# Expert weight streaming in finer pieces, and a final normalisation shared between the Vector and GpSimd engines

A Trainium2 kernel in raw Bass, reviewed for correctness before it was run.

## The reference

~~~python
import jax, jax.numpy as jnp
from jax import lax
import numpy as np
D_MODEL = 1024
BATCH = 1
SEQ = 256
DEPTH = 1
CONV_WIDTH = D_MODEL
CONV_K = 3
RWKV_HEAD = 64
RWKV_HEADS = D_MODEL // RWKV_HEAD
RWKV_WIDTH = RWKV_HEADS * RWKV_HEAD
DECAY_LORA = 64
AAA_LORA = 64
GATE_LORA = 160
N_EXPERTS = 32
TOP_K = 4
D_FF = D_MODEL
SWIGLU_ALPHA = 1.702
SWIGLU_LIMIT = 7.0
MOE_BLOCK = 256
NORM_EPS = 1e-5
GN_EPS = 64e-5
CONV_COLS = 3 * CONV_WIDTH
RWKV_COLS = 3 * RWKV_WIDTH + DECAY_LORA + AAA_LORA + GATE_LORA
GATE_COLS = 2 * D_MODEL
PROJ_COLS = CONV_COLS + RWKV_COLS + GATE_COLS
kernel_name = "hybrid_conv_rwkv7_moe_block"
def rmsnorm(x, g):
    xf = x.astype(jnp.float32)
    y = xf * lax.rsqrt(jnp.mean(xf * xf, axis=-1, keepdims=True) + NORM_EPS)
    return (y * g.astype(jnp.float32)).astype(x.dtype)
def short_conv_mixer(p, conv_w):
    gb, gc, xin = jnp.split(p, 3, axis=-1)
    u = gc * xin
    s = u.shape[1]
    up = jnp.pad(u, ((0, 0), (CONV_K - 1, 0), (0, 0)))
    conv = sum(conv_w[j] * up[:, j:j + s] for j in range(CONV_K))
    return gb * conv
def rwkv7_time_mix(p, mu, w0, w2, a0, a2, g2, k_k, k_a, r_k, ln_g, ln_b):
    f32 = jnp.float32
    bsz, s, _ = p.shape
    p = p.astype(f32)
    p_prev = jnp.pad(p, ((0, 0), (1, 0), (0, 0)))[:, :-1]
    p = p + (p_prev - p) * mu
    r, k, v, wd, ad, gd = jnp.split(
        p, [RWKV_WIDTH, 2 * RWKV_WIDTH, 3 * RWKV_WIDTH,
            3 * RWKV_WIDTH + DECAY_LORA, 3 * RWKV_WIDTH + DECAY_LORA + AAA_LORA], axis=-1)
    w = -jax.nn.softplus(-(w0 + jnp.tanh(wd) @ w2)) - 0.5
    decay = jnp.exp(-jnp.exp(w))
    a = jax.nn.sigmoid(a0 + ad @ a2)
    g = jax.nn.sigmoid(gd) @ g2
    heads = lambda t: t.reshape(bsz, s, RWKV_HEADS, RWKV_HEAD)
    kk = heads(k * k_k)
    kk = kk / jnp.maximum(jnp.sqrt(jnp.sum(kk * kk, axis=-1, keepdims=True)), 1e-12)
    k = k * (1.0 + (a - 1.0) * k_a)
    r_h, k_h, v_h, w_h, a_h = heads(r), heads(k), heads(v), heads(decay), heads(a)
    def step(state, inp):
        r_t, w_t, k_t, v_t, kk_t, a_t = inp
        sa = jnp.einsum('bhij,bhj->bhi', state, kk_t)
        state = (state * w_t[:, :, None, :]
                 + jnp.einsum('bhi,bhj->bhij', -sa, kk_t * a_t)
                 + jnp.einsum('bhi,bhj->bhij', v_t, k_t))
        return state, jnp.einsum('bhij,bhj->bhi', state, r_t)
    xs = tuple(jnp.moveaxis(t, 1, 0) for t in (r_h, w_h, k_h, v_h, kk, a_h))
    s0 = jnp.zeros((bsz, RWKV_HEADS, RWKV_HEAD, RWKV_HEAD), f32)
    _, y = lax.scan(step, s0, xs)
    y = jnp.moveaxis(y, 0, 1)
    mean = jnp.mean(y, axis=-1, keepdims=True)
    var = jnp.mean(jnp.square(y - mean), axis=-1, keepdims=True)
    y = ((y - mean) * lax.rsqrt(var + GN_EPS)).reshape(bsz, s, RWKV_WIDTH) * ln_g + ln_b
    bonus = (jnp.sum(r_h * k_h * r_k, axis=-1, keepdims=True) * v_h).reshape(bsz, s, RWKV_WIDTH)
    return (y + bonus) * g
def clamped_swiglu(u):
    glu, lin = jnp.split(u, 2, axis=-1)
    glu = jnp.minimum(glu, SWIGLU_LIMIT)
    lin = jnp.clip(lin, -SWIGLU_LIMIT, SWIGLU_LIMIT)
    return glu * jax.nn.sigmoid(SWIGLU_ALPHA * glu) * (lin + 1.0)
def moe_ffn(h, router_w, router_b, w1, b1, w2, b2):
    t, d = h.shape
    logits = (h @ router_w + router_b).astype(jnp.float32)
    top_val, top_idx = lax.top_k(logits, TOP_K)
    gates = jax.nn.softmax(top_val, axis=-1).astype(h.dtype)
    n_assign = t * TOP_K
    flat_e = top_idx.reshape(-1)
    order = jnp.argsort(flat_e)
    sorted_e = flat_e[order]
    counts = jnp.bincount(flat_e, length=N_EXPERTS).astype(jnp.int32)
    padded = (counts + MOE_BLOCK - 1) // MOE_BLOCK * MOE_BLOCK
    start = jnp.cumsum(counts) - counts
    padded_end = jnp.cumsum(padded)
    padded_start = padded_end - padded
    slot_sorted = (padded_start[sorted_e] + jnp.arange(n_assign, dtype=jnp.int32) - start[sorted_e]).astype(jnp.int32)
    slot = jnp.zeros((n_assign,), jnp.int32).at[order].set(slot_sorted)
    n_blocks = -(-n_assign // MOE_BLOCK) + N_EXPERTS
    n_slots = n_blocks * MOE_BLOCK
    slot_token = jnp.full((n_slots,), t, jnp.int32).at[slot].set(
        jnp.arange(n_assign, dtype=jnp.int32) // TOP_K)
    block_expert = jnp.minimum(
        jnp.searchsorted(padded_end, jnp.arange(n_blocks, dtype=jnp.int32) * MOE_BLOCK, side='right'),
        N_EXPERTS - 1)
    h_pad = jnp.concatenate([h, jnp.zeros((1, d), h.dtype)], axis=0)
    xb = h_pad[slot_token].reshape(n_blocks, MOE_BLOCK, d)
    def expert_block(args):
        xblk, e = args
        u = xblk @ w1[e] + b1[e]
        return clamped_swiglu(u) @ w2[e] + b2[e]
    yb = lax.map(expert_block, (xb, block_expert)).reshape(n_slots, d)
    return jnp.einsum('tkd,tk->td', yb[slot].reshape(t, TOP_K, d), gates)
def setup_inputs(seed: int = 0) -> dict:
    key = jax.random.key(seed)
    ks = jax.random.split(key, 24)
    L = DEPTH
    nrm = lambda k, shape, scale: jax.random.normal(k, shape, jnp.float32) * scale
    return {
        "x": nrm(ks[0], (BATCH, SEQ, D_MODEL), 1.0),
        "norm_mix_g": 1.0 + nrm(ks[1], (L, D_MODEL), 0.02),
        "w_in": nrm(ks[2], (L, D_MODEL, PROJ_COLS), D_MODEL ** -0.5),
        "conv_w": nrm(ks[3], (L, CONV_K, CONV_WIDTH), CONV_K ** -0.5),
        "shift_mu": jax.random.uniform(ks[4], (L, RWKV_COLS), jnp.float32),
        "decay_w0": jax.random.uniform(ks[5], (L, RWKV_WIDTH), jnp.float32, minval=-6.0, maxval=-1.0),
        "decay_w2": nrm(ks[6], (L, DECAY_LORA, RWKV_WIDTH), 0.1 * DECAY_LORA ** -0.5),
        "iclr_a0": nrm(ks[7], (L, RWKV_WIDTH), 0.5),
        "iclr_a2": nrm(ks[8], (L, AAA_LORA, RWKV_WIDTH), 0.1 * AAA_LORA ** -0.5),
        "gate_g2": nrm(ks[9], (L, GATE_LORA, RWKV_WIDTH), GATE_LORA ** -0.5),
        "k_k": 0.85 + nrm(ks[10], (L, RWKV_WIDTH), 0.02),
        "k_a": 1.0 + nrm(ks[11], (L, RWKV_WIDTH), 0.02),
        "r_k": nrm(ks[12], (L, RWKV_HEADS, RWKV_HEAD), 0.1),
        "ln_x_g": 1.0 + nrm(ks[13], (L, RWKV_WIDTH), 0.02),
        "ln_x_b": nrm(ks[14], (L, RWKV_WIDTH), 0.01),
        "w_out": nrm(ks[15], (L, D_MODEL, D_MODEL), D_MODEL ** -0.5),
        "norm_ffn_g": 1.0 + nrm(ks[16], (L, D_MODEL), 0.02),
        "router_w": nrm(ks[17], (L, D_MODEL, N_EXPERTS), D_MODEL ** -0.5),
        "router_b": nrm(ks[18], (L, N_EXPERTS), 0.01),
        "exp_w1": nrm(ks[19], (L, N_EXPERTS, D_MODEL, 2 * D_FF), D_MODEL ** -0.5),
        "exp_b1": nrm(ks[20], (L, N_EXPERTS, 2 * D_FF), 0.01),
        "exp_w2": nrm(ks[21], (L, N_EXPERTS, D_FF, D_MODEL), D_FF ** -0.5),
        "exp_b2": nrm(ks[22], (L, N_EXPERTS, D_MODEL), 0.01),
        "norm_final_g": 1.0 + nrm(ks[23], (D_MODEL,), 0.02),
    }
def reference(x, norm_mix_g, w_in, conv_w, shift_mu, decay_w0, decay_w2, iclr_a0, iclr_a2,
              gate_g2, k_k, k_a, r_k, ln_x_g, ln_x_b, w_out, norm_ffn_g, router_w, router_b,
              exp_w1, exp_b1, exp_w2, exp_b2, norm_final_g):
    bsz, s, d = x.shape
    h = x
    for l in range(DEPTH):
        xn = rmsnorm(h, norm_mix_g[l])
        p = xn @ w_in[l]
        p_conv, p_rwkv, p_gate = jnp.split(p, [CONV_COLS, CONV_COLS + RWKV_COLS], axis=-1)
        y_conv = short_conv_mixer(p_conv, conv_w[l])
        y_rwkv = rwkv7_time_mix(p_rwkv, shift_mu[l], decay_w0[l], decay_w2[l], iclr_a0[l],
                                iclr_a2[l], gate_g2[l], k_k[l], k_a[l], r_k[l],
                                ln_x_g[l], ln_x_b[l]).astype(h.dtype)
        gate_conv, gate_rwkv = jnp.split(jax.nn.sigmoid(p_gate), 2, axis=-1)
        h = h + (gate_conv * y_conv + gate_rwkv * y_rwkv) @ w_out[l]
        hn = rmsnorm(h, norm_ffn_g[l]).reshape(bsz * s, d)
        h = h + moe_ffn(hn, router_w[l], router_b[l], exp_w1[l], exp_b1[l],
                        exp_w2[l], exp_b2[l]).reshape(bsz, s, d)
    return rmsnorm(h, norm_final_g)
_drawn_inputs = setup_inputs
def setup_inputs(seed=0):
    import zlib
    import numpy as np
    out = dict(_drawn_inputs(seed))
    spreads = {}
    factors = {'decay_w2': 8.0,
     'k_k': 3.589,
     'k_a': 4.402,
     'ln_x_g': 3.316,
     'ln_x_b': 5.148,
     'exp_b1': 8.0,
     'exp_b2': 8.0,
     'norm_final_g': 2.9}
    for name, (base, spread) in spreads.items():
        noise = np.random.default_rng([zlib.crc32(name.encode()), seed]).standard_normal(out[name].shape)
        drawn = base * np.exp(spread * noise) if base else spread * noise
        out[name] = __import__('jax').numpy.asarray(drawn.astype(out[name].dtype))
    for name, factor in factors.items():
        out[name] = (out[name] * factor).astype(out[name].dtype)
    return out
~~~

## The kernel before

This version passed the check below.

Parts that the change does not touch are left out, as marked.

~~~python
from contextlib import ExitStack
import numpy as np
import concourse.bass as bass
from concourse import mybir
ALU = mybir.AluOpType
ACT = mybir.ActivationFunctionType
F32 = mybir.dt.float32
BF16 = mybir.dt.bfloat16
I32 = mybir.dt.int32
U32 = mybir.dt.uint32
AX_X = mybir.AxisListType.X
P = 128
T = 256
D = 1024
TT = T // P
KT = D // P
HEAD = 64
E = 32
TOP = 4
CAP = 64
NORM_EPS, GN_EPS = 1e-5, 64e-5
ALPHA, LIMIT = 1.702, 7.0
KAPPA = float(np.exp(-0.5))
FAR = 1.0e4
COL_GB, COL_GC, COL_XIN = 0, D, 2 * D
COL_R, COL_K, COL_V = 3 * D, 4 * D, 5 * D
COL_LORA = 6 * D
LORA = 288
COL_GATE_CONV = COL_LORA + LORA
COL_GATE_RWKV = COL_GATE_CONV + D
CHUNK = 512
NCH = T // HEAD
CONSTS = [("ident", P), ("above", P), ("head_ones", P), ("ones", P), ("slot", P), ("expert", E), ("pick", E),
# ... lines 34 to 39 left out
NCONST = _n
PARAMS = [("norm_mix_g", 8), ("mu_r", 8), ("mu_k", 8), ("mu_v", 8), ("mu_lora", 3), ("w0", 8), ("a0", 8),
# ... lines 42 to 46 left out
NPAR = _n
# ... lines 48 to 60 left out
def build(nc, x, w_in, w_out, norm_ffn_g, norm_final_g, w2, a2, g2, router_w, router_b,
          exp_w1, exp_b1, exp_w2, exp_b2, params, consts, out):
    with ExitStack() as ctx:
        def sb(name, shape, dt=F32):
            return ctx.enter_context(nc.sbuf_tensor(name, shape, dt))
        def sem(name):
            return ctx.enter_context(nc.semaphore(name))
        ring = sb("ring", [P, 16, 2048])
        work = sb("work", [P, 7, 2048])
        arr = lambda t: t.rearrange("p (m t) -> p m t", m=KT)
        Kt, KK, AA, R, V, G1 = (arr(ring[:, 6 + i]) for i in range(6))
        i_XN, i_CS, i_GC, i_GB, i_SW, i_XI, i_G2, i_TMP, i_BON, i_G = range(10)
        flat = lambda i: work[:, i] if i < 7 else ring[:, 5 + i]
        XN, CS, GC, GB, SW, XI, G2, TMP, BON, G = (arr(flat(i)) for i in range(10))
        Y = SW
        cst = sb("cst", [P, NCONST])
        par = sb("par", [P, NPAR])
        inv = sb("inv", [P, 35])
        col = sb("col", [P, 64])
        spare = ring[:, 15]
        late = sb("late", [P, 400])
        hots = sb("hots", [P, TT * TOP * E])
# ... lines 83 to 85 left out
        zb, ub = left0[:, 0:KT * HEAD], left0[:, KT * HEAD:2 * KT * HEAD]
        st = sb("st", [P, 2, KT, HEAD])
        cm = sb("cm", [P, KT, NCH])
        ce = sb("ce", [P, KT, NCH])
        dec = sb("dec", [P, KT, NCH - 1])
        gn = sb("gn", [P, 2, 4, KT])
        C = lambda n, w=P: cst[:, C_AT[n]:C_AT[n] + w]
        pc = lambda n, m, h=P: par[0:h, P_AT[n] + m:P_AT[n] + m + 1]
        ps = [ctx.enter_context(nc.psum_tensor(f"ps{i}", [P, 512], F32)) for i in range(8)]
        UNIT = KT * HEAD
        unit = lambda t, i: t[:, i * UNIT:(i + 1) * UNIT]
        mE, mAK, mRK, mRB = ([unit(flat(i), c) for c in range(NCH)] for i in (i_XN, i_CS, i_TMP, i_GC))
        temps = (flat(i_GB), spare)
        mAT, mA, mA2, mL = ([unit(t, i) for t in temps] for i in range(4))
        mE1, mP, mPT = mAT, mA, mA2
        yt = [unit(flat(i_GB), i) for i in range(2)]
        sq = left1[:, 0:UNIT]
        gffn, gfin = flat(i_GB)[:, 1024:2048], flat(i_CS)[:, 0:1024]
        const_in = sem("const_in")
        x_in = [sem(f"x_in{t}") for t in range(TT)]
        b1_in = sem("b1_in")
        factors_ready = sem("factors_ready")
        y_centred = sem("y_centred")
        y_squared = sem("y_squared")
        y_var = sem("y_var")
        y_root = sem("y_root")
        y_normed = sem("y_normed")
        y_turned = sem("y_turned")
        lora_in = sem("lora_in")
        slot_in = [sem(f"slot_in{i}") for i in range(12)]
        xres_in = sem("xres_in")
        late_in = sem("late_in")
        h3_cast = sem("h3_cast")
        h3_left = sem("h3_left")
        group_in = [sem(f"group_in{i}") for i in range(4)]
        w2_half_in = [sem(f"w2_half_in{i}") for i in range(4)]
        gfin_in = sem("gfin_in")
        merged = sem("merged")
        dve_chain = sem("dve_chain")
        act_chain = sem("act_chain")
        act_rms = sem("act_rms")
        dve_rms = sem("dve_rms")
        xt_ready = sem("xt_ready")
        xn_ready = sem("xn_ready")
        blk_done = sem("blk_done")
        blk_scaled = sem("blk_scaled")
        blk_shifted = sem("blk_shifted")
        blk_copied = sem("blk_copied")
        lora_act = sem("lora_act")
        dve_step = sem("dve_step")
        pe_sum = sem("pe_sum")
        act_step = sem("act_step")
        pe_l = [sem(f"pe_l{i}") for i in range(2)]
        dve_l = [sem(f"dve_l{i}") for i in range(2)]
        act_l = [sem(f"act_l{i}") for i in range(2)]
        e1_made = [sem(f"e1_made{i}") for i in range(2)]
# ... lines 142 to 150 left out
        xt_done = sem("xt_done")
        dve_h = sem("dve_h")
        act_h = sem("act_h")
        pe_h = sem("pe_h")
# ... lines 155 to 184 left out
        NIN = len(stream)
        stream += [(w_out, 0, CHUNK), (w_out, CHUNK, CHUNK)]
        LOADS = [n % 3 for n in range(NIN)] + [0, 1]
# ... lines 188 to 197 left out
        N_SHIFT = 27
# ... lines 199 to 201 left out
        NPE, ND, NA = 21, 15, 7
# ... lines 203 to 209 left out
        GROUP = [8, 4, 12, 0]
        def group(u, j):
            return (3 * u + j) % 4
        def slot(u, k):
# ... lines 214 to 216 left out
        HB = flat(i_XN).rearrange("p (t d) -> p t d", t=TT)
        HN = flat(i_CS).rearrange("p (t d) -> p t d", t=TT)
        HNT = arr(flat(i_XI))
# ... lines 220 to 249 left out
        def _(sp):
            for t in range(TT):
                sp.dma_start(flat(i_G2)[:, t * D:(t + 1) * D], x[0, t * P:(t + 1) * P, :]).then_inc(x_in[t], 16)
            sp.dma_start(cst[:], consts).then_inc(const_in, 16)
            sp.dma_start(par[:], params).then_inc(const_in, 16)
            for n, (w, c0, width) in enumerate(stream):
                if n >= 3:
                    sp.wait_ge(blk_done, blocks_until(buffer_before(n)))
                s, _ = chunk_in(n)
                sp.dma_start(chunk(n)[:, :, 0:width],
                             w[0].rearrange("(k p) n -> p k n", p=P)[:, :, c0:c0 + width]).then_inc(s, 16)
                if n == 2:
                    sp.dma_start(flat(i_GB)[0:64, 0:D], w2[0]).then_inc(lora_in, 16)
                    sp.dma_start(flat(i_GB)[64:128, 0:D], a2[0]).then_inc(lora_in, 16)
                    sp.dma_start(flat(i_GB)[:, D:2 * D], g2[0, 0:P]).then_inc(lora_in, 16)
                    sp.dma_start(flat(i_XI)[0:32, 0:D], g2[0, P:P + 32]).then_inc(lora_in, 16)
            def load_expert(e, it, u):
                for j in range(2):
                    sp.wait_ge(w_used, it * 12 + 4 * j + 4)
                    src = exp_w1[0, bass.ds(e, 1), j * 4 * P:(j + 1) * 4 * P, :].rearrange(
                        "a (p s) n -> p (a s n)", s=4)
                    g = group(u, j)
                    dst = ring[:, GROUP[g]:GROUP[g] + 4, :].rearrange("p s n -> p (s n)")
                    sp.dma_start(dst, src).then_inc(group_in[g], 16)
                g = group(u, 2)
                for j in range(2):
                    sp.wait_ge(w_used, it * 12 + 2 * j + 10)
                    src = exp_w2[0, bass.ds(e, 1), j * 4 * P:(j + 1) * 4 * P, :].rearrange(
                        "a (p s) n -> p (a s n)", s=4)
                    dst = ring[:, GROUP[g] + 2 * j:GROUP[g] + 2 * j + 2, :].rearrange("p s n -> p (s n)")
                    sp.dma_start(dst, src).then_inc((group_in, w2_half_in)[j][g], 16)
            with sp.Fori(0, E // 4) as i:
                for u in range(4):
                    load_expert(i * 4 + u, i * 4 + u, u)
            sp.wait_ge(rounds_in, 1)
            n_rounds = sp.value_load(rounds[0:1, 0:1], min_val=1, max_val=4)
            with sp.If(n_rounds > 1):
                with sp.Fori(1, n_rounds) as r:
                    with sp.Fori(0, E // 4) as i:
                        for u in range(4):
                            load_expert(i * 4 + u, r * E + i * 4 + u, u)
            with sp.Else():
                sp.nop()
            for t in range(TT):
                sp.wait_ge(out_ready, t + 1)
                sp.dma_start(out[0, t * P:(t + 1) * P, :], HB[:, t, :]).then_inc(out_done, 16)
            sp.wait_ge(out_done, 16 * TT)
        @block.tensor
        def _(pe):
            mm = nc.tensor.matmul
            pe.wait_ge(const_in, 32)
            pe.wait_ge(xt_ready, 2)
            xs = ring[:, 11]
            for k in range(KT):
                if k >= 4:
# ... lines 305 to 359 left out
            toks = lambda c: slice(HEAD * c, HEAD * c + HEAD)
            def product(bank, lhs, rhs, opens=None, closes=None):
                for m in range(KT):
                    for q in range(2):
# ... lines 364 to 378 left out
            for pair in range(2):
                A, B = (4, 6), (5, 7)
# ... lines 381 to 422 left out
            Z, U, S_, Y_ = 0, 1, 2, 3
# ... lines 424 to 433 left out
            for c in range(NCH):
                if c:
                    pe.wait_ge(s_taken, c)
                    product(Z, heads(KK, c), state(c), False, True).then_inc(z_done, 1)
                if c >= 2:
                    turn_y(c - 2)
# ... lines 440 to 449 left out
                if c < NCH - 1:
                    product(S_, heads(AA, c), mat(ub), False, True).then_inc(s_made, 1)
                    product(Z, mat(mAK[c + 1]), heads(V, c + 1), True, False)
                product(Y_, mat(mRB[c]), mat(ub), False, True).then_inc(y_made, 1)
            pe.wait_ge(y_made, NCH)
            pe.sem_inc(w_used, 8)
            OUT = ((4, 5), (0, 1))
            def out_product(t, half, k0, n=4):
                s, v = chunk_in(NIN + half)
                pe.wait_ge(s, v)
# ... lines 460 to 463 left out
            def turn_hn(t):
                pe.wait_ge(dve_h, 2 + 2 * t)
                for k in range(KT):
                    last = nc.tensor.transpose(ps[(2, 6)[t] + k // 4][:, (k % 4) * P:(k % 4) * P + P],
# ... lines 468 to 492 left out
            route(1)
            pe.wait_ge(dve_h, 6)
            mm(ps[7][:, 0:E], C("above"), msk[:, 0, :], start=True, stop=True)
            mm(ps[7][:, E:2 * E], C("ones"), msk[:, 0, :], start=True, stop=False)
            mm(ps[7][:, E:2 * E], C("above"), msk[:, 1, :], start=False, stop=True)
            mm(ps[7][:, 2 * E:3 * E], C("ones"), msk[:, 0, :], start=True, stop=False)
            mm(ps[7][:, 2 * E:3 * E], C("ones"), msk[:, 1, :], start=False, stop=True).then_inc(pe_h, 1)
            def every_fourth(k):
                return slice(4 * P * (k // 4) + k % 4, 4 * P * (k // 4 + 1), 4)
            def gather():
                for k in range(KT):
                    for t in range(TT):
                        for s in range(3):
                            last = mm(ps[6][:, k * CAP:(k + 1) * CAP], H3[:, t, s, every_fourth(k)],
                                      sel[:, t, :], start=t + s == 0, stop=t + s == 3)
                last.then_inc(gathered, 1)
            def combine(count):
                pe.wait_ge(y_ready, count)
                for t in range(TT):
                    for half in range(2):
                        last = mm(ps[2 * t + half][:, :], gts[64 * half:64 * half + 64, t * P:(t + 1) * P],
                                  yb[64 * half:64 * half + 64, :], start=False, stop=False, skip_group_check=True)
                last.then_inc(combined, 1)
            pe.wait_ge(y_ready, 1)
            pe.wait_ge(gt_ready, 1)
            zeros = yb.bitcast(BF16)
            for i in range(4):
                last = mm(ps[i][:, :], zeros[:, 0:P], zeros[:, 0:512], start=True, stop=True)
            last.then_inc(outs_zeroed, 1)
            pe.wait_ge(sel_ready, 1)
            pe.wait_ge(h3_cast, 3 * TT)
            gather()
            def expert(r, i, u):
                it = r * E + i * 4 + u
                turn_no = r * (E // 4) + i
                pe.wait_ge(u_free, it + 1)
                pe.wait_ge(oh_ready, it + 1)
                for part in range(2):
                    for half in range(2):
                        last = mm(ps[4 + part][64 * half:64 * half + 64, :], oh[:, :],
                                  b1s[0:3 * E, part * D + half * 512:part * D + half * 512 + 512],
                                  start=True, stop=False)
                last.then_inc(b1_used, 1)
                pe.wait_ge(xe_ready, it + 1)
                for k in range(8):
                    if k % 4 == 0:
                        pe.wait_ge(group_in[group(u, k // 4)], turn_no * 48 + 16 * visits(u, k // 4))
                    for part in range(2):
                        for half in range(2):
                            last = mm(ps[4 + part][64 * half:64 * half + 64, :], xe[:, k * CAP:(k + 1) * CAP],
                                      ring[:, slot(u, k), part * D + half * 512:part * D + half * 512 + 512],
                                      start=False, stop=k == 7)
                    last.then_inc(w_used, 1)
                combine(it + 1)
                pe.wait_ge(sel_ready, it + 2)
                gather()
                pe.wait_ge(act_ready, it + 1)
                for c in range(4):
                    last = nc.tensor.transpose(ps[4][:, c * P:(c + 1) * P], actb[:, every_fourth(c)], C("ident"))
                last.then_inc(act_turned, 1)
                pe.wait_ge(gsel_ready, (it + 1) * 2)
                for t in range(TT):
                    last = nc.tensor.transpose(ps[7][:, t * P:(t + 1) * P], gsel[:, t, :], C("ident"))
                last.then_inc(gate_turned, 1)
                pe.wait_ge(gt_ready, it + 2)
                for half in range(2):
                    last = mm(ps[7][64 * half:64 * half + 64, :], oh[:, :], b2s[:, half * 512:half * 512 + 512],
                              start=True, stop=False)
                last.then_inc(b2_used, 1)
                pe.wait_ge(at_ready, it + 1)
                for j in range(4):
                    if j == 0:
                        pe.wait_ge(group_in[group(u, 2)], turn_no * 48 + 16 * visits(u, 2))
                    if j == 2:
                        pe.wait_ge(w2_half_in[group(u, 2)], turn_no * 16 + 16)
                    for i in range(2):
                        k = 2 * j + i
                        lhs = actT[:, (k % 4) * P + (k // 4) * CAP:(k % 4) * P + (k // 4) * CAP + CAP]
                        for half in range(2):
                            last = mm(ps[7][64 * half:64 * half + 64, :], lhs,
                                      ring[:, slot(u, 8 + j), i * D + half * 512:i * D + half * 512 + 512],
                                      start=False, stop=k == 7)
                    last.then_inc(w_used, 1)
            n_rounds = pe.value_load(rounds[0:1, 0:1], min_val=1, max_val=4)
            with pe.Fori(0, n_rounds) as r:
                with pe.Fori(0, E // 4) as i:
                    for u in range(4):
                        expert(r, i, u)
            combine(n_rounds * E + 1)
        @block.scalar
        def _(act):
            af = nc.scalar.activation
            for t in range(TT):
                act.wait_ge(x_in[t], 16)
                af(flat(i_SW)[:, 0:D], flat(i_G2)[:, t * D:(t + 1) * D], ACT.Square,
                   accum_out=col[:, t:t + 1]).then_inc(act_rms, 1)
                act.wait_ge(act_rms, t + 1)
            act.wait_ge(dve_rms, 1)
            af(col[:, 4:6], col[:, 2:4], ACT.Sqrt).then_inc(act_rms, 1)
            for k in range(KT):
                act.wait_ge(xt_done, k + 1)
                af(XN[:, k, :], ps[k % 4][:, 0:T], ACT.Copy, scale=pc("norm_mix_g", k)).then_inc(xn_ready, 1)
            act.wait_ge(dve_rms, 3)
            for b in range(N_SHIFT):
                h = blocks[b][2]
                act.wait_ge(blk_done, b + 1)
                af(shifted(b), ps[b % 4][0:h, 0:T], ACT.Copy, scale=inv[0:h, b:b + 1]).then_inc(blk_scaled, 1)
# ... lines 600 to 607 left out
            for kind, dst in enumerate((SW, AA, G, GC, XI, GB, G1, G2)):
                for m in range(KT):
                    act.wait_ge(blk_done, b + 1)
                    o, i = dst[:, m, :], ps[b % 4][:, 0:T]
                    if kind == 0:
                        af(o, i, ACT.Sigmoid, bias=pc("w0", m)).then_inc(blk_copied, 1)
                    elif kind == 1:
                        af(o, i, ACT.Sigmoid, bias=pc("a0", m)).then_inc(blk_copied, 1)
                    elif kind < 6:
# ... lines 617 to 620 left out
                if kind == 3:
                    act.wait_ge(dve_step, 2)
                    af(flat(i_TMP), flat(i_TMP), ACT.Sqrt).then_inc(act_step, 1)
                if kind == 4:
                    act.wait_ge(dve_step, 3)
                    af(flat(i_SW), flat(i_SW), ACT.Exp, scale=-KAPPA).then_inc(act_step, 1)
                    af(flat(i_TMP), flat(i_CS), ACT.Exp, scale=-KAPPA).then_inc(act_step, 1)
                    act.wait_ge(act_step, 3)
                    af(flat(i_CS), flat(i_CS), ACT.Exp, scale=KAPPA).then_inc(act_step, 1)
                    af(dec[:], dec[:], ACT.Exp, scale=-KAPPA).then_inc(act_step, 1)
            act.wait_ge(act_step, 5)
            af(gn[:, 0, 0, 0:1], col[:, 31:32], ACT.Sqrt).then_inc(act_step, 1)
            act.dma_start(rw, router_w[0].rearrange("(k p) e -> p k e", p=P)).then_inc(late_in, 16)
            act.dma_start(rb, router_b[0:1, :].partition_broadcast(P)).then_inc(late_in, 16)
            toks = lambda c: slice(HEAD * c, HEAD * c + HEAD)
            by_m = lambda t: t.rearrange("p (m n) -> p m n", m=KT)
            for pair in range(2):
                A, B = (4, 6), (5, 7)
# ... lines 639 to 663 left out
            def root_y(c):
                act.wait_ge(y_var, c + 1)
                af(gn[:, c % 2, 2, :], gn[:, c % 2, 1, :], ACT.Sqrt, scale=1.0 / HEAD,
                   bias=col[:, 31:32]).then_inc(y_root, 1)
            for c in range(NCH):
                take_z(c)
# ... lines 670 to 681 left out
            for t in range(TT):
                act.dma_start(HB[:, t, :], x[0, t * P:(t + 1) * P, :]).then_inc(xres_in, 16)
            square_y(NCH - 1)
            root_y(NCH - 1)
            def root_of_squares(t, src, dst, squared, ready, n, signal):
                act.wait_ge(ready, n)
                af(squared[:, t, :], HB[:, t, :], ACT.Square, accum_out=col[:, src + t:src + t + 1]).then_inc(act_chain, 1)
                squares[0] += 1
                act.wait_ge(act_chain, squares[0])
                af(col[:, dst + t:dst + t + 1], col[:, src + t:src + t + 1], ACT.Sqrt, scale=1.0 / D,
                   bias=col[:, 30:31]).then_inc(signal, 1)
            squares = [0]
            GC_rows = flat(i_GC).rearrange("p (t d) -> p t d", t=TT)
            def part(s_, t):
                if s_ == 0:
                    act.wait_ge(dve_h, 2 + 2 * t)
                else:
                    act.wait_ge(h3_left, 2 * (s_ - 1) + t + 1)
                af(H3[:, t, s_, :], HN[:, t, :] if s_ == 0 else h3tmp[t], ACT.Copy).then_inc(h3_cast, 1)
            act.wait_ge(b2_split, 6)
            for t in range(TT):
                root_of_squares(t, 8, 12, HN, dve_h, 1 + 2 * t, act_h)
                for half in range(2):
                    act.wait_ge(pe_h, 3 * t + half + 1)
                    af(HNT[:, 4 * half:4 * half + 4, t * P:(t + 1) * P],
                       ps[(2, 6)[t] + half][:, :].rearrange("p (k n) -> p k n", k=4), ACT.Copy).then_inc(act_h, 1)
                part(0, t)
            for t in range(TT):
                part(1, t)
            act.wait_ge(dve_h, 5)
            af(ge[:, :, 0:TOP], ge[:, :, 0:TOP], ACT.Exp).then_inc(act_h, 1)
            for t in range(TT):
                part(2, t)
            act.wait_ge(h3_cast, 6)
            act.dma_start(gfin, norm_final_g.partition_broadcast(P)).then_inc(gfin_in, 16)
            act.wait_ge(gathered, 1)
            af(xe, ps[6][:, :], ACT.Copy).then_inc(xe_ready, 1)
            act.wait_ge(rounds_in, 1)
            n_rounds = act.value_load(rounds[0:1, 0:1], min_val=1, max_val=4)
            with act.Fori(0, n_rounds) as r:
                with act.Fori(0, E) as e:
                    it = r * E + e
                    act.wait_ge(glu_ready, it + 1)
                    af(sig, glu, ACT.Sigmoid, scale=ALPHA).then_inc(sig_ready, 1)
                    act.wait_ge(gathered, it + 2)
                    af(xe, ps[6][:, :], ACT.Copy).then_inc(xe_ready, 1)
                    act.wait_ge(act_turned, it + 1)
                    af(actT, ps[4][:, :], ACT.Copy).then_inc(at_ready, 1)
            for t in range(TT):
                root_of_squares(t, 16, 20, GC_rows, dve_h, 8 + t, act_h)
        @block.gpsimd
        def _(pool):
            nb = 3 * E
            ptt, pcp = nc.gpsimd.tensor_tensor, nc.gpsimd.tensor_copy
            by_m = lambda t: t.rearrange("p (m n) -> p m n", m=KT)
            def first_e(pair):
                for p in range(2):
                    pool.wait_ge(pe_l[p], pair * NPE + 5)
                    ptt(by_m(mE1[p]), by_m(mAT[p]), C("ident64", 64).unsqueeze(1).to_broadcast([P, KT, HEAD]),
                        ALU.add).then_inc(e1_made[p], 1)
            per_feature = lambda name: par[:, P_AT[name]:P_AT[name] + KT].unsqueeze(2).to_broadcast([P, KT, T])
            first_e(0)
            pool.wait_ge(dve_step, 6)
            pool.wait_ge(blk_copied, 8 * KT)
            ptt(G, G, G2, ALU.mult).then_inc(factors_ready, 1)
            ptt(BON, BON, per_feature("ln_b"), ALU.add).then_inc(factors_ready, 1)
            pool.wait_ge(factors_ready, 2)
            ptt(BON, BON, G, ALU.mult).then_inc(factors_ready, 1)
            pool.wait_ge(factors_ready, 3)
            ptt(BON, BON, XI, ALU.add).then_inc(factors_ready, 1)
            ptt(G, G, per_feature("ln_g"), ALU.mult).then_inc(factors_ready, 1)
            pool.wait_ge(factors_ready, 5)
            first_e(1)
            pool.wait_ge(b1_in, 48)
            pcp(b1s[0:nb, :], b1f[0:nb, :]).then_inc(b1_split, 1)
            pool.wait_ge(b1_split, 1)
            ptt(b1f[0:nb, :], b1f[0:nb, :], b1s[0:nb, :], ALU.subtract).then_inc(b1_split, 1)
            pool.wait_ge(b1_split, 2)
            pcp(b1m, b1f[0:nb, :]).then_inc(b1_split, 1)
            pool.wait_ge(b1_split, 3)
            pcp(b1s[E:2 * E, :], b1m[E:2 * E, :]).then_inc(b1_split, 1)
            pool.wait_ge(b1_split, 4)
            ptt(b1f[2 * E:nb, :], b1f[2 * E:nb, :], b1m[2 * E:nb, :], ALU.subtract).then_inc(b1_split, 1)
            pool.wait_ge(b1_split, 5)
            pcp(b1s[2 * E:nb, :], b1f[2 * E:nb, :]).then_inc(b1_split, 1)
            pool.wait_ge(b1_split, 6)
            pool.sem_inc(b1_split, 1)
            pool.wait_ge(b2_in, 48)
            nc.gpsimd.tensor_copy(b2s, b2f).then_inc(b2_split, 1)
            pool.wait_ge(b2_split, 1)
            nc.gpsimd.tensor_tensor(b2f, b2f, b2s, ALU.subtract).then_inc(b2_split, 1)
            pool.wait_ge(b2_split, 2)
            nc.gpsimd.tensor_copy(b2m, b2f).then_inc(b2_split, 1)
            pool.wait_ge(b2_split, 3)
            nc.gpsimd.tensor_tensor(b2f[2 * E:nb, :], b2f[2 * E:nb, :], b2m[2 * E:nb, :], ALU.subtract).then_inc(b2_split, 1)
            pool.wait_ge(b2_split, 4)
            nc.gpsimd.tensor_copy(b2s[E:2 * E, :], b2m[E:2 * E, :]).then_inc(b2_split, 1)
            pool.wait_ge(b2_split, 5)
            nc.gpsimd.tensor_copy(b2s[2 * E:nb, :], b2f[2 * E:nb, :]).then_inc(b2_split, 1)
            pool.wait_ge(b2_split, 6)
            for s_ in range(2):
                for t in range(TT):
                    pool.wait_ge(h3_cast, 2 * s_ + t + 1)
                    nc.gpsimd.tensor_tensor(h3tmp[t], HN[:, t, :] if s_ == 0 else h3tmp[t], H3[:, t, s_, :],
                                            ALU.subtract).then_inc(h3_left, 1)
        @block.vector
        def _(v):
            tt, ts, stt, cp = nc.vector.tensor_tensor, nc.vector.tensor_scalar, nc.vector.scalar_tensor_tensor, nc.vector.tensor_copy
            linked = [0]
            def link(ins):
                linked[0] += 1
                ins.then_inc(dve_chain, 1)
                v.wait_ge(dve_chain, linked[0])
            def per_feature(name, n=T):
                return par[:, P_AT[name]:P_AT[name] + KT].unsqueeze(2).to_broadcast([P, KT, n])
            def root_mean(src, dst, signal):
                ts(col[:, dst:dst + 2], col[:, src:src + 2], 1.0 / D, NORM_EPS, ALU.mult, ALU.add).then_inc(signal, 1)
            nc.vector.memset(col[:, 30:31], NORM_EPS)
            link(nc.vector.memset(col[:, 31:32], GN_EPS))
            v.wait_ge(act_rms, 2)
            root_mean(0, 2, dve_rms)
            v.wait_ge(act_rms, 3)
            link(nc.vector.reciprocal(col[:, 6:8], col[:, 4:6]))
            for t in range(TT):
                last = ts(ring[:, 11, t * D:(t + 1) * D], flat(i_G2)[:, t * D:(t + 1) * D], col[:, 6 + t:7 + t], None, ALU.mult)
                last.then_inc(xt_ready, 1)
            v.wait_ge(xt_ready, 2)
            v.sem_inc(dve_rms, 1)
            v.wait_ge(const_in, 32)
            link(ts(inv[:, 0:3], par[:, P_AT["mu_lora"]:P_AT["mu_lora"] + 3], -1.0, 1.0, ALU.mult, ALU.add))
            for i, n in enumerate(("mu_k", "mu_r", "mu_v", "k_a")):
                link(ts(inv[:, 3 + 8 * i:11 + 8 * i], par[:, P_AT[n]:P_AT[n] + 8], -1.0, 1.0, ALU.mult, ALU.add))
            v.sem_inc(dve_rms, 1)
            for b in range(N_SHIFT):
# ... lines 816 to 818 left out
                o = shifted(b)
                stt(o[:, 1:T], ps[b % 4][0:h, 0:T - 1], mu, o[:, 1:T], ALU.mult, ALU.add).then_inc(blk_shifted, 1)
            v.wait_ge(blk_shifted, N_SHIFT)
            link(tt(KK, Kt, per_feature("k_k"), ALU.mult))
# ... lines 823 to 879 left out
            for pair in range(2):
                A, B = (4, 6), (5, 7)
# ... lines 882 to 919 left out
            def centre(c):
                v.wait_ge(y_made, c + 1)
                link(nc.vector.tensor_reduce(stat(c, 0), by_m(ps[3][:, :]), AX_X, ALU.add))
                stt(by_m(yt[c % 2]), wide(stat(c, 0)), -1.0 / HEAD, by_m(ps[3][:, :]), ALU.mult, ALU.add).then_inc(y_centred, 1)
                v.wait_ge(y_centred, c + 1)
                v.sem_inc(y_taken, 1)
# ... lines 926 to 951 left out
            OUT = ((4, 5), (0, 1))
            v.wait_ge(xres_in, 16 * TT)
            v.wait_ge(late_in, 16 * 3)
            for t in range(TT):
                for half in range(2):
                    s_ = slice(512 * half, 512 * half + 512)
                    v.wait_ge(wout_done, 2 * t + half + 1)
                    last = tt(HB[:, t, s_], HB[:, t, s_], ps[OUT[t][half]][:, :], ALU.add)
                last.then_inc(dve_h, 1)
                v.wait_ge(act_h, 1 + 3 * t)
                link(nc.vector.reciprocal(col[:, 14 + t:15 + t], col[:, 12 + t:13 + t]))
                stt(HN[:, t, :], HB[:, t, :], col[:, 14 + t:15 + t], gffn, ALU.mult, ALU.mult).then_inc(dve_h, 1)
            for t in range(TT):
                v.wait_ge(pe_h, 3 + 3 * t)
# ... lines 966 to 984 left out
            v.sem_inc(dve_h, 1)
            nc.vector.memset(yb, 0.0).then_inc(y_ready, 1)
            nc.vector.memset(gts, 0.0).then_inc(gt_ready, 1)
            v.wait_ge(pe_h, 7)
            link(ts(rk[:, :, 0:E], msk[:], -FAR, FAR, ALU.mult, ALU.add))
# ... lines 990 to 999 left out
            def pick_rows(e):
                tt(sel[:], C("slot", CAP).unsqueeze(1).to_broadcast([P, TT, CAP]),
                   rk[:, :, bass.ds(e, 1)].to_broadcast([P, TT, CAP]), ALU.is_equal).then_inc(sel_ready, 1)
            def pick_gates(e):
                for t in range(TT):
                    ts(gsel[:, t, :], C("slot"), rk[:, t, bass.ds(e, 1)], gw[:, t, bass.ds(e, 1)],
                       ALU.is_equal, ALU.mult).then_inc(gsel_ready, 1)
            def pick_bias(e):
                ts(oh[:], C("ones", CAP)[0:3 * E], cst[0:3 * E, bass.ds(e + C_AT["pick"], 1)], None,
                   ALU.mult).then_inc(oh_ready, 1)
            pick_rows(0)
            pick_gates(0)
            pick_bias(0)
            with v.Fori(0, n_rounds) as r:
                with v.Fori(0, E) as e:
                    it = r * E + e
                    v.wait_ge(gathered, it + 1)
                    pick_rows(e + 1)
                    v.wait_ge(w_used, it * 12 + 24)
                    ts(glu, ps[4][:, :], LIMIT, None, ALU.min).then_inc(glu_ready, 1)
                    ts(lin, ps[5][:, :], LIMIT, -LIMIT, ALU.min, ALU.max).then_inc(u_free, 1)
                    v.wait_ge(u_free, it + 2)
                    v.wait_ge(glu_ready, it + 1)
                    stt(lin, lin, 1.0, glu, ALU.add, ALU.mult).then_inc(lin_ready, 1)
                    v.wait_ge(sig_ready, it + 1)
                    v.wait_ge(lin_ready, it + 1)
                    tt(actb, lin, sig, ALU.mult).then_inc(act_ready, 1)
                    v.wait_ge(gate_turned, it + 1)
                    v.wait_ge(combined, it + 1)
                    cp(gts, ps[7][:, 0:T]).then_inc(gt_ready, 1)
                    pick_gates(e + 1)
                    v.wait_ge(b2_used, it + 1)
                    pick_bias(e + 1)
                    v.wait_ge(w_used, it * 12 + 28)
                    cp(yb, ps[7][:, :]).then_inc(y_ready, 1)
                v.wait_ge(sel_ready, (r + 1) * E + 1)
                v.wait_ge(gsel_ready, (r + 1) * (2 * E) + 2)
                ts(rk[:], rk[:], -float(CAP), None, ALU.add).then_inc(round_ready, 1)
                v.wait_ge(round_ready, r + 1)
            v.wait_ge(combined, n_rounds * E + 1)
            for t in range(TT):
                for half in range(2):
                    s_ = slice(512 * half, 512 * half + 512)
                    last = tt(HB[:, t, s_], HB[:, t, s_], ps[2 * t + half][:, :], ALU.add)
                last.then_inc(dve_h, 1)
            v.wait_ge(gfin_in, 16)
            for t in range(TT):
                v.wait_ge(act_h, 8 + t)
                link(nc.vector.reciprocal(col[:, 22 + t:23 + t], col[:, 20 + t:21 + t]))
                stt(HB[:, t, :], HB[:, t, :], col[:, 22 + t:23 + t], gfin, ALU.mult, ALU.mult).then_inc(out_ready, 1)
_DIRECT = ["x", "w_in", "w_out", "norm_ffn_g", "norm_final_g", "decay_w2", "iclr_a2", "gate_g2", "router_w",
           "router_b", "exp_w1", "exp_b1", "exp_w2", "exp_b2"]
def kernel(**inputs):
    import concourse.bacc as bacc
    from concourse.bass_utils import run_bass_kernel_spmd
    nc = bacc.Bacc("TRN2", target_bir_lowering=False, num_devices=1)
    arrays = {n: np.ascontiguousarray(inputs[n]) for n in _DIRECT}
    mu = np.asarray(inputs["shift_mu"])[0]
    lora = np.concatenate([mu[3 * D:], np.zeros(3 * P - LORA, np.float32)])
    conv = np.asarray(inputs["conv_w"])[0]
    one = lambda n: np.asarray(inputs[n]).reshape(-1)
    parts = [one("norm_mix_g"), mu[0:D], mu[D:2 * D], mu[2 * D:3 * D], lora, one("decay_w0"), one("iclr_a0"),
             one("k_k"), one("k_a"), one("r_k"), one("ln_x_g"), one("ln_x_b"), conv[0], conv[1], conv[2]]
    arrays["params"] = np.ascontiguousarray(np.concatenate([p.reshape(-1, P) for p in parts]).T)
    arrays["consts"] = constants()
    args = [nc.dram_tensor(f"in_{n}", a.shape, mybir.dt.from_np(a.dtype), kind="ExternalInput").ap()
            for n, a in arrays.items()]
    args.append(nc.dram_tensor("out_0", (1, T, D), F32, kind="ExternalOutput").ap())
# ... lines 1068 to 1071 left out
~~~

## The change

The second half of `exp_w1` for the second expert of every turn is loaded as two DMAs of two ring slots each. The first can start as soon as two slots are free, and the tensor engine can start on it before the second has landed. At the tail, the last combine signals per token tile through `last_sum`, so the residual add starts earlier. The product with `norm_final_g` is formed while the scalar engine computes the root of squares, one tile on Vector and one on GpSimd. A dummy `Sqrt` loads the activation table ahead of its use.

~~~diff
--- before.py
+++ after.py
@@ -100,8 +100,9 @@
         mE1, mP, mPT = mAT, mA, mA2
         yt = [unit(flat(i_GB), i) for i in range(2)]
         sq = left1[:, 0:UNIT]
         gffn, gfin = flat(i_GB)[:, 1024:2048], flat(i_CS)[:, 0:1024]
+        HG = (flat(i_CS)[:, 1024:2048], flat(i_GB)[:, 0:1024])
         const_in = sem("const_in")
         x_in = [sem(f"x_in{t}") for t in range(TT)]
         b1_in = sem("b1_in")
         factors_ready = sem("factors_ready")
@@ -119,8 +120,11 @@
         h3_left = sem("h3_left")
         group_in = [sem(f"group_in{i}") for i in range(4)]
         w2_half_in = [sem(f"w2_half_in{i}") for i in range(4)]
         gfin_in = sem("gfin_in")
+        refill_in = sem("refill_in")
+        last_sum = sem("last_sum")
+        scaled_on_pool = sem("scaled_on_pool")
         merged = sem("merged")
         dve_chain = sem("dve_chain")
         act_chain = sem("act_chain")
         act_rms = sem("act_rms")
@@ -264,8 +268,15 @@
                     sp.dma_start(flat(i_GB)[:, D:2 * D], g2[0, 0:P]).then_inc(lora_in, 16)
                     sp.dma_start(flat(i_XI)[0:32, 0:D], g2[0, P:P + 32]).then_inc(lora_in, 16)
             def load_expert(e, it, u):
                 for j in range(2):
+                    if (u, j) == (1, 1):
+                        rows_w1 = exp_w1[0, bass.ds(e, 1), 4 * P:8 * P, :].rearrange("a (p s) n -> p (a s) n", s=4)
+                        for half, done in ((0, refill_in), (1, group_in[group(u, j)])):
+                            sp.wait_ge(w_used, it * 12 + 6 + 2 * half)
+                            g0 = GROUP[group(u, j)] + 2 * half
+                            sp.dma_start(ring[:, g0:g0 + 2, :], rows_w1[:, 2 * half:2 * half + 2, :]).then_inc(done, 16)
+                        continue
                     sp.wait_ge(w_used, it * 12 + 4 * j + 4)
                     src = exp_w1[0, bass.ds(e, 1), j * 4 * P:(j + 1) * 4 * P, :].rearrange(
                         "a (p s) n -> p (a s n)", s=4)
                     g = group(u, j)
@@ -534,9 +545,11 @@
                                   start=True, stop=False)
                 last.then_inc(b1_used, 1)
                 pe.wait_ge(xe_ready, it + 1)
                 for k in range(8):
-                    if k % 4 == 0:
+                    if (u, k) == (1, 4):
+                        pe.wait_ge(refill_in, turn_no * 16 + 16)
+                    elif k == 0 or (u, k) == (1, 6) or (k == 4 and u != 1):
                         pe.wait_ge(group_in[group(u, k // 4)], turn_no * 48 + 16 * visits(u, k // 4))
                     for part in range(2):
                         for half in range(2):
                             last = mm(ps[4 + part][64 * half:64 * half + 64, :], xe[:, k * CAP:(k + 1) * CAP],
@@ -577,9 +590,14 @@
             with pe.Fori(0, n_rounds) as r:
                 with pe.Fori(0, E // 4) as i:
                     for u in range(4):
                         expert(r, i, u)
-            combine(n_rounds * E + 1)
+            pe.wait_ge(y_ready, n_rounds * E + 1)
+            for t in range(TT):
+                for half in range(2):
+                    last = mm(ps[2 * t + half][:, :], gts[64 * half:64 * half + 64, t * P:(t + 1) * P],
+                              yb[64 * half:64 * half + 64, :], start=False, stop=False, skip_group_check=True)
+                last.then_inc(last_sum, 1)
         @block.scalar
         def _(act):
             af = nc.scalar.activation
             for t in range(TT):
@@ -726,8 +744,9 @@
                     act.wait_ge(gathered, it + 2)
                     af(xe, ps[6][:, :], ACT.Copy).then_inc(xe_ready, 1)
                     act.wait_ge(act_turned, it + 1)
                     af(actT, ps[4][:, :], ACT.Copy).then_inc(at_ready, 1)
+            af(gn[:, 0, 0, 0:1], col[:, 31:32], ACT.Sqrt)
             for t in range(TT):
                 root_of_squares(t, 16, 20, GC_rows, dve_h, 8 + t, act_h)
         @block.gpsimd
         def _(pool):
@@ -783,8 +802,11 @@
                 for t in range(TT):
                     pool.wait_ge(h3_cast, 2 * s_ + t + 1)
                     nc.gpsimd.tensor_tensor(h3tmp[t], HN[:, t, :] if s_ == 0 else h3tmp[t], H3[:, t, s_, :],
                                             ALU.subtract).then_inc(h3_left, 1)
+            pool.wait_ge(dve_h, 9)
+            pool.wait_ge(gfin_in, 16)
+            ptt(HG[1], HB[:, 1, :], gfin, ALU.mult).then_inc(scaled_on_pool, 1)
         @block.vector
         def _(v):
             tt, ts, stt, cp = nc.vector.tensor_tensor, nc.vector.tensor_scalar, nc.vector.scalar_tensor_tensor, nc.vector.tensor_copy
             linked = [0]
@@ -1035,19 +1057,23 @@
                 v.wait_ge(sel_ready, (r + 1) * E + 1)
                 v.wait_ge(gsel_ready, (r + 1) * (2 * E) + 2)
                 ts(rk[:], rk[:], -float(CAP), None, ALU.add).then_inc(round_ready, 1)
                 v.wait_ge(round_ready, r + 1)
-            v.wait_ge(combined, n_rounds * E + 1)
-            for t in range(TT):
+            v.wait_ge(gfin_in, 16)
+            for t in range(TT):
+                v.wait_ge(last_sum, t + 1)
                 for half in range(2):
                     s_ = slice(512 * half, 512 * half + 512)
                     last = tt(HB[:, t, s_], HB[:, t, s_], ps[2 * t + half][:, :], ALU.add)
                 last.then_inc(dve_h, 1)
-            v.wait_ge(gfin_in, 16)
+            v.wait_ge(dve_h, 8)
+            link(tt(HG[0], HB[:, 0, :], gfin, ALU.mult))
             for t in range(TT):
                 v.wait_ge(act_h, 8 + t)
                 link(nc.vector.reciprocal(col[:, 22 + t:23 + t], col[:, 20 + t:21 + t]))
-                stt(HB[:, t, :], HB[:, t, :], col[:, 22 + t:23 + t], gfin, ALU.mult, ALU.mult).then_inc(out_ready, 1)
+                if t:
+                    v.wait_ge(scaled_on_pool, 1)
+                ts(HB[:, t, :], HG[t], col[:, 22 + t:23 + t], None, ALU.mult).then_inc(out_ready, 1)
 _DIRECT = ["x", "w_in", "w_out", "norm_ffn_g", "norm_final_g", "decay_w2", "iclr_a2", "gate_g2", "router_w",
            "router_b", "exp_w1", "exp_b1", "exp_w2", "exp_b2"]
 def kernel(**inputs):
     import concourse.bacc as bacc
~~~

## The check

The check is the build for the chip, then a run in the instruction-level simulator with its race detector on. The run must end, and the outputs must be finite and agree with the reference within bounds. The ways it can end:

A. it passes
B. a data race: two accesses to the same memory (SBUF, PSUM or DRAM) that nothing orders, a PSUM bank conflict among them
C. a semaphore race: a wait that different increments can meet, or an increment or clear that is not ordered with a wait and can change what the wait sees
D. deadlock or hang: instructions wait on each other for ever, whether the build finds the cycle, the simulator stops, or the run times out
E. NaN or inf turns up in an output or on the way
F. wrong values: finite, but they differ from the reference by more than the check allows
G. a read of memory that was never written or still holds another tile's data, or an access out of bounds
H. the build refuses the kernel: no space, an operand or instruction that the hardware rules do not allow, or a check of the builder such as low-precision accumulation
I. the chip stops the program with an error

## The review, before the run

**Ring slots (SBUF).** The vector wait `it * 12 + 24`, placed after eight w1 steps, fixes the starting value of `w_used` at 16. Load number n = 3·it + j uses group n % 4. For u = 1, j = 1 this is group 0, last read by k = 0..3 of the expert before.
- The new waits are `it * 12 + 6 + 2 * half`, so 18 and 20 for it = 1. 18 is 16 + 2, after k = 1; 20 is after k = 3. No slot is overwritten early.
- `"a (p s) n -> p (a s) n"` cut to two values of `s` gives the same row-to-slot layout as the whole load.

**`refill_in`.** One DMA per turn adds 16, and the wait is `turn_no * 16 + 16`. The next turn's load needs `w_used` from far beyond this wait. Safe.

**`group_in[0]`.** This deserves the least trust. Its increments in one turn are 16 from n = 0, 16 from half 1 of n = 4 (u = 1, j = 1), and 16 from n = 8, the first w2 half of u = 2. Totals and wait values agree: 16, 32, 48. The order between them is the question.
- Before the change PE waited for 32 at k = 4 of expert 1. Now k = 4 waits on `refill_in`, and the wait for 32 has moved to `(u, k) == (1, 6)`.
- The n = 8 DMA is guarded by `sp.wait_ge(w_used, it * 12 + 2 * j + 10)`, which is 34 for it = 2, j = 0.
- 34 = 16 + 12 + 6, reached when k = 5 of expert 1 completes. That is before PE passes its wait at k = 6.
- So SP may issue n = 8, which adds to `group_in[0]`, while PE still waits there for 32. Nothing has shown that half 1 of n = 4 has landed: SP never waits for it, and `refill_in` covers only half 0.
- With half 1 at 8 of its 16 increments and n = 8 also at 8, the count reads 16 + 8 + 8 = 32. PE would then read slots 10 and 11 partly stale.

The Trainium skill's "DMA: Bandwidth & Descriptors" describes this case: two DMAs in flight on one semaphore can fill each other's count, and completion is not FIFO per issuing engine. The kernel's own style agrees, since the w2 halves have separate `w2_half_in` semaphores and the x tiles have separate `x_in[t]`.

The w2 split puts its first half on `group_in`; this split puts its second half there. With the two semaphores exchanged, the k = 4 wait would precede the increment to 34. The other w2 loads (n = 2, 5, 11) still follow a wait at k = 4.

In a real run half 1 probably lands long before, so values would likely be right. A detector that looks at ordering should still object.

**Tail.**
- `last_sum` counts 1 and 2. Vector reads banks 0 and 1 while PE writes 2 and 3; the banks are disjoint.
- `combined` loses its last increment, and its only remaining waits are `it + 1` inside the loop.
- `dve_h` stands at 7 before the tail, then 8 and 9. Pool waits for 9 before reading `HB[:, 1, :]`; Vector waits for 8 before reading tile 0.
- `HG[0]` covers the old `HN` tile 1 and `HG[1]` the old `yt`. Their visible readers finished long before, chained through `h3_cast`, `pe_h` and the expert loop. `gfin` and `gffn` are disjoint from both.
- `HB[:, 1, :]` is overwritten only after `act_h` reaches 9 and `scaled_on_pool` reaches 1. Tile 0 is covered by `link` and `act_h` 8.
- The dummy `Sqrt` writes a `gn` cell with no visible reader left.
- `(HB * gfin) * r` differs from the old product only in rounding.

**Deadlock and build.** SP's new waits need only expert 0 on data already loaded. Three more semaphores and a [128, 2, 2048] DMA are ordinary.

Chances: A 0.13, B 0.06, C 0.75, D 0.01, E 0.01, F 0.01, G 0.01, H 0.02, I 0.00.

Forecast: C

## The result

The version failed with a semaphore race.

~~~text
SemaphoreRace: SP (I-207) increments semaphore 128:group_in0 from 32 to 48 and is not ordered after PE (I-3526)'s wait for it >= 32, which can be met by SP (I-163) (incremented it to 32) and also by this update: on hardware the wait may pass after either.
~~~

## The repair

A later version passed the same check. Against the failing version:

~~~diff
--- before.py
+++ after.py
@@ -265,19 +265,19 @@
                 if n == 2:
                     sp.dma_start(flat(i_GB)[0:64, 0:D], w2[0]).then_inc(lora_in, 16)
                     sp.dma_start(flat(i_GB)[64:128, 0:D], a2[0]).then_inc(lora_in, 16)
                     sp.dma_start(flat(i_GB)[:, D:2 * D], g2[0, 0:P]).then_inc(lora_in, 16)
                     sp.dma_start(flat(i_XI)[0:32, 0:D], g2[0, P:P + 32]).then_inc(lora_in, 16)
             def load_expert(e, it, u):
                 for j in range(2):
                     if (u, j) == (1, 1):
                         rows_w1 = exp_w1[0, bass.ds(e, 1), 4 * P:8 * P, :].rearrange("a (p s) n -> p (a s) n", s=4)
-                        for half, done in ((0, refill_in), (1, group_in[group(u, j)])):
+                        for half, done in ((0, group_in[group(u, j)]), (1, refill_in)):
                             sp.wait_ge(w_used, it * 12 + 6 + 2 * half)
                             g0 = GROUP[group(u, j)] + 2 * half
                             sp.dma_start(ring[:, g0:g0 + 2, :], rows_w1[:, 2 * half:2 * half + 2, :]).then_inc(done, 16)
                         continue
                     sp.wait_ge(w_used, it * 12 + 4 * j + 4)
                     src = exp_w1[0, bass.ds(e, 1), j * 4 * P:(j + 1) * 4 * P, :].rearrange(
                         "a (p s) n -> p (a s n)", s=4)
                     g = group(u, j)
                     dst = ring[:, GROUP[g]:GROUP[g] + 4, :].rearrange("p s n -> p (s n)")
@@ -540,21 +540,21 @@
                 pe.wait_ge(oh_ready, it + 1)
                 for part in range(2):
                     for half in range(2):
                         last = mm(ps[4 + part][64 * half:64 * half + 64, :], oh[:, :],
                                   b1s[0:3 * E, part * D + half * 512:part * D + half * 512 + 512],
                                   start=True, stop=False)
                 last.then_inc(b1_used, 1)
                 pe.wait_ge(xe_ready, it + 1)
                 for k in range(8):
-                    if (u, k) == (1, 4):
+                    if (u, k) == (1, 6):
                         pe.wait_ge(refill_in, turn_no * 16 + 16)
-                    elif k == 0 or (u, k) == (1, 6) or (k == 4 and u != 1):
+                    if k % 4 == 0:
                         pe.wait_ge(group_in[group(u, k // 4)], turn_no * 48 + 16 * visits(u, k // 4))
                     for part in range(2):
                         for half in range(2):
                             last = mm(ps[4 + part][64 * half:64 * half + 64, :], xe[:, k * CAP:(k + 1) * CAP],
                                       ring[:, slot(u, k), part * D + half * 512:part * D + half * 512 + 512],
                                       start=False, stop=k == 7)
                     last.then_inc(w_used, 1)
                 combine(it + 1)
                 pe.wait_ge(sel_ready, it + 2)
~~~

## Which parts matter

Each of these was run through the same check:

- only the part of the repair at lines 274 to 274 (from `for half, done in ((0, refill_in), (1, group_in[group(u, j)])):`) of the failing version: passed the check
- only the part of the repair at lines 549 to 551 (from `if (u, k) == (1, 4):`) of the failing version: passed the check

## Why

The fault lies in which semaphore each half of the split load raises, and where PE waits for it. The failing loop `for half, done in ((0, refill_in), (1, group_in[group(u, j)])):` put half 0 on `refill_in` and half 1 on `group_in[0]`. PE waited for `refill_in` at k = 4 of u = 1. Its wait for `group_in[0]` moved to `(u, k) == (1, 6)`.

In the first turn `group_in[0]` is raised three times:
- u = 0, j = 0 takes it to 16.
- Half 1 of u = 1, j = 1 takes it to 32. By its value this is I-163.
- The first w2 half of u = 2 takes it to 48. By its value this is I-207.

Beyond SP's earlier waits, which ask for lower counts of `w_used`, the third load is held back by `sp.wait_ge(w_used, it * 12 + 2 * j + 10)`, which is 34 for it = 2, j = 0. `w_used` stands at 16 before expert 0 (from the vector engine's wait for `it * 12 + 24`) and at 28 after it. It reaches 34 when k = 5 of expert 1 completes.

PE's wait for 32 comes after that, at k = 6. Nothing on PE's side of that wait holds SP back, and no earlier wait shows that half 1 has landed: `refill_in` covers only half 0, issued before it. So either update may meet the wait, which is what the message says.

The full repair exchanges the two semaphores and puts the waits back in matching order. PE waits for `group_in[0]` >= 32 (half 0) at k = 4, before the k = 5 increment that lets SP go to 48. It waits for `refill_in` (half 1) at k = 6. The next `refill_in` load needs `w_used` >= 68, reached when k = 3 of expert 4 completes. This is a cure: each wait names the DMA that filled the slots read next, and the early start on half 0 is kept.

The runs of parts show that either hunk alone passes, by different routes:
- Only the PE lines: half 1 still raises `group_in[0]`, but the wait for 32 is at k = 4, before the increment to 34. The update to 48 is now ordered after the wait.
- Only the SP line: the wait for 32 stays at k = 6, and nothing orders the update to 48 after it. But the k = 4 wait on `refill_in` now means half 1, which SP issues after half 0. If half 1 done implies half 0 done, the count was already 32 before 34 could be reached, so the later update is not needed to meet the wait.

In both part versions the matmuls of k = 4 and 5 read half 0's slots after a wait on half 1 only. That no data race was reported suggests that the detector orders these two DMAs by their issue on SP; no message states its rule. On the chip the same reliance can hold. The Trainium skill, in "DMA: Bandwidth & Descriptors", says that an engine's increment lands only after that engine's earlier writes. Two 128-partition DMAs should each use all 16 engines. Both part versions also make k = 4 wait for half 1, which gives up the early start; no timing was run.

The tail (`last_sum`, `scaled_on_pool`, `HG`, the dummy `Sqrt`) is the same in the failing and the passing version and plays no part.

## On a chip

In principle yes: the Trainium skill's "DMA: Bandwidth & Descriptors" reports that two DMAs in flight on one semaphore can fill each other's count, so PE could read slots 10 and 11 partly stale. It would take a large skew between DMA engines, since by the code 12 MiB of other loads (the w2 load of u = 1 and both w1 loads of u = 2) are issued between half 1 and the load that takes the count to 48. No chip run was shown.

## The review in hindsight

The forecast of C was right. The step that decided it was comparing the guard of the next load on `group_in[0]` with the place of PE's wait: "34 = 16 + 12 + 6, reached when k = 5 of expert 1 completes. That is before PE passes its wait at k = 6." The review noted that totals and wait values agree and went on to order, which is where the fault was. The exchange it proposed is the full repair.

There is one small flaw. "The other w2 loads (n = 2, 5, 11) still follow a wait at k = 4" does not hold for n = 2 in the first turn. That load needs only `w_used` >= 10, below the 16 reached before expert 0, so it follows no such wait. It is safe because it is the first increment of `group_in[2]`.

The review also did not consider that either side of the exchange alone would pass.

## What to carry to other kernels

When a load is split and one piece gets a new semaphore, or a wait moves later in a loop, find the next increment of each shared semaphore and the exact count that releases it. Check whether the consumer's wait comes before the event that releases that increment, and if it does not, what else shows that the awaited DMA has landed; matching totals do not show this. Here the repair put the old shared semaphore on the piece that is waited for first. Check that each wait names the DMA whose data is read next. A pass of the race detector does not show that waits and data are paired: two mismatched pairings passed here.
